# A change to a kernel

A Trainium2 kernel in raw Bass. Each change is traced through the code before it is run; then its result is given, and at the end why.

## The inputs

From the reference program:

~~~python
D_MODEL = 1024
BATCH = 1
SEQ = 512
DEPTH = 2
N_MIXERS = 2
N_HEADS = 16
HEAD_DIM = D_MODEL // N_HEADS
CONV_WIDTH = 3
BRANCHES = ((128, 1), (512, 4), (2048, 16))
NUM_BUCKETS = 32
MAX_DISTANCE = 2048
D_FF = ((8 * D_MODEL // 3 + 255) // 256) * 256
EPS = 1e-6
NEG_INF = -1e30
N_MIXERS_2 = 4
EXPAND = 2
D_INNER = EXPAND * D_MODEL
SSD_HEAD_DIM = 64
SSD_HEADS = D_INNER // SSD_HEAD_DIM
SSD_GROUPS = 8
SSD_HPG = SSD_HEADS // SSD_GROUPS
SSD_STATE = 128
SSD_CONV = 5
SSD_CHUNK = 128
SSD_CONV_DIM = D_INNER + 2 * SSD_GROUPS * SSD_STATE
SSD_PROJ = D_INNER + SSD_CONV_DIM + 2 * SSD_HEADS
GLA_HEADS = 4
GLA_DK = D_MODEL // 2 // GLA_HEADS
GLA_DV = D_INNER // GLA_HEADS
GLA_RANK = 16
GLA_NORMALIZER = 16.0
GLA_CHUNK = 64
GLA_QK = GLA_HEADS * GLA_DK
GLA_PROJ = 2 * GLA_QK + 2 * D_INNER + 2 * GLA_RANK
HY_ORDER = 2
HY_SHORT = 3
HY_EMB = 33
HY_BANDS = (HY_EMB - 1) // 2
HY_FFN = 64
HY_INNER = 2
HY_FAST_PCT = 0.3
HY_SLOW_PCT = 1.5
HY_TARGET = 1e-2
ML_HEADS = 4
def setup_inputs(seed=0):
    out = dict(first_inputs(seed))
    for name, value in second_inputs(seed + 1).items():
        if name != "x":
            out[name + "_2"] = value
    return out
def setup_inputs(seed=0):
    import zlib
    import numpy as np
    out = dict(_drawn_inputs(seed))
    spreads = {}
    factors = {'ssd_d_2': 6.162,
     'ssd_gnorm_2': 3.195,
     'gla_norm_2': 3.527,
     'gla_b_gate_2': 8.0,
     'gla_onorm_2': 18.215,
     'final_norm_2': 8.001}
    for name, (base, spread) in spreads.items():
        noise = np.random.default_rng([zlib.crc32(name.encode()), seed]).standard_normal(out[name].shape)
        drawn = base * np.exp(spread * noise) if base else spread * noise
        out[name] = jnp.asarray(drawn.astype(out[name].dtype))
    for name, factor in factors.items():
        out[name] = (out[name] * factor).astype(out[name].dtype)
    return out
~~~

## The kernel

This version passes the check below. Parts that the changes do not touch are left out, as marked.

~~~python
from contextlib import ExitStack, contextmanager
import concourse.bass as bass
import numpy as np
from concourse import mybir
F32 = mybir.dt.float32
F32R = mybir.dt.float32r
I32 = mybir.dt.int32
ALU = mybir.AluOpType
ACT = mybir.ActivationFunctionType
AX_X = mybir.AxisListType.X
ds = bass.ds
P = 128
SEQ = 512
NT = SEQ // P
# ... lines 15 to 23 left out
SSD_HEADS = 32
# ... lines 25 to 51 left out
U_SSD, U_SSD_OUT = 108, 132
U_GQK, U_GV, U_GLA_OUT = 140, 144, 160
U_END = 168
SSD_UNITS = [("x", 0), ("bc", 0)]
# ... lines 56 to 58 left out
UNIT_OF = {u: U_SSD + n for n, u in enumerate(SSD_UNITS)}
# ... lines 60 to 131 left out
def build(nc, A, out, stop=None):
# ... lines 133 to 138 left out
    with ExitStack() as ctx:
# ... lines 140 to 142 left out
        def S(name):
            if name not in sems:
                sems[name] = ctx.enter_context(nc.semaphore(name))
            return sems[name]
        bank = [ctx.enter_context(nc.psum_tensor(f"bank{i}", [P, 512], F32)) for i in range(8)]
# ... lines 148 to 158 left out
        rstd = sb("rstd", [P, SEQ])
# ... lines 160 to 214 left out
        def tapcol(tap, k):
            return vecT[:, ds(TAP + 32 * tap + k, 1)]
        def sq2(k):
            return tile(m_ffn[1]["f1sil"], k % 2) if k else rstd[:, :]
        def v3(ap, a):
            return ap.rearrange("p (a b) -> p a b", a=a)
        def bc(ap, n):
# ... lines 222 to 259 left out
        def conv_tile(g, q):
            return tile(m_ssd["xc"], q) if q < 3 else m_ssd[f"xC{g % 2}"][:, :]
# ... lines 262 to 264 left out
            return tile(m_ssd["MT"], n % 3)
# ... lines 266 to 268 left out
        DTH = 2 * SSD_HEADS
        def headed(name, k=0):
            return m_ssd[name][0:DTH, SEQ * k:SEQ * (k + 1)]
        def dirs_of(ap):
            return (ap[0:SSD_HEADS], ap[SSD_HEADS:DTH])
        def last_of(ap, d):
            at = (P - 1) * (1 - d)
            return v3(dirs_of(ap)[d], NT)[:, :, at:at + 1]
        def in_bank(g, q):
            return bank[q if g == 0 else q % 2]
# ... lines 279 to 292 left out
        mm = S("mm")
# ... lines 294 to 298 left out
        MID, LAST_NORM = 4, 6
# ... lines 300 to 305 left out
        def _(sp):
# ... lines 307 to 337 left out
            taps = A["ssd_conv_w_2"][0].rearrange("a (r p) -> (a r) p", p=P)
            sp.dma_start(m_in["vrows"][:, P:2 * P], taps[0:P]).then_inc(S("vec_in"), 16)
            sp.dma_start(m_in["vrows"][0:32, 2 * P:3 * P], taps[P:160]).then_inc(S("vec_in"), 16)
# ... lines 341 to 378 left out
            if on("ssd"):
                W = A["ssd_w_in_2"][0]
                def decay_rows(n):
# ... lines 382 to 384 left out
                    for d in range(2):
                        src = bass.AP(tensor=cums.tensor, offset=(SSD_HEADS * d + HPG * g) * SEQ + P * c, ap=[[0, P], [SEQ, HPG], [1, P]])
                        sp.dma_start(v3(m_ssd[f"rows{n % 2}{d}"][:, :], HPG), src).then_inc(S(f"row_in{n % 2}"), 16)
                def cums_out():
                    sp.wait_ge(S("cum_ready"), 1)
                    sp.dma_start(cums, m_ssd["stt"][0:DTH, 0:SEQ]).then_inc(S("cums_out"), 16)
# ... lines 391 to 429 left out
        def _(pool):
# ... lines 431 to 458 left out
            def coupled(n):
# ... lines 460 to 470 left out
                pool.tensor_tensor(coupling(n), coupling(n), acc[:, :], ALU.add).then_inc(S("p_ready"), 1)
# ... lines 472 to 510 left out
        def _(act):
            chain = Chain(act, S("act_chain"))
            def high(n, s, k=None):
                act.wait_ge(raw_full[s], 32 * (n // 2 + 1 if k is None else k))
                if not isinstance(n, int) or n >= 2:
                    act.wait_ge(mm, 2 * (n - 1))
                w = unit_width(n)
                act.activation(whi[s][:, 0:w], raw[s][:, 0:w], ACT.Copy).then_inc(w_hi, 1)
# ... lines 519 to 531 left out
            def copy(dst, src, sem, scale=1.0):
                act.activation(dst, src, ACT.Copy, scale=scale).then_inc(sem, 1)
# ... lines 534 to 550 left out
            def spread(j):
                act.wait_ge(S("spread"), j + 1)
                copy(rstd[:, :], bank[7][:, :], S("rstd_ready"))
# ... lines 554 to 559 left out
            copy(vecT[:, 0:first], bank[7][:, 0:first], S("vec_ready"))
# ... lines 561 to 564 left out
            for k in range(KT):
                act.wait_ge(S("x_turn"), k + 1)
                copy(tile(hHi, k), bank[k][:, :], S("h_hi"), scale=gain(0, k))
# ... lines 568 to 574 left out
            copy(vecT[:, first:NVEC], bank[4][:, first:NVEC], S("vec_ready"))
            copy(vecT[:, TAP:TAP + 192], bank[4][:, TAP:TAP + 192], S("vec_ready"))
            spread(0)
            if on("attn"):
                act.wait_ge(S("toe_mm"), 2)
                copy(m_toe["toe"][:, 0:SEQ], bank[5][0:HEADS, :], S("toe_ready"))
                copy(m_toe["toe"][:, SEQ:640], bank[6][0:HEADS, 0:P], S("toe_ready"))
# ... lines 582 to 585 left out
            for i in range(2):
                for s in range(2):
                    ahead(U_CONV_B, i, s)
                    for b in range(2):
                        k = 4 * i + 2 * s + b
                        act.wait_ge(S("y_mixed"), k + 1)
                        copy(tile(m_conv["yHi"], k), t32[k % 2][:, :], S("y_hi"))
# ... lines 593 to 603 left out
            def ffn(j, u_up, u_down):
# ... lines 605 to 617 left out
                def next_square(i):
                    if j == 0:
                        split_square(2, i)
                    else:
# ... lines 622 to 624 left out
                        act.activation(sq2(i), tile(xT, i), ACT.Square, scale=col("final_norm", i)).then_inc(S("sq2_ready"), 1)
# ... lines 626 to 633 left out
            if on("attn"):
# ... lines 635 to 638 left out
                def projected(at):
# ... lines 640 to 642 left out
                    u = UNIT_OF[kind, i]
                    if kind == "tv":
                        act.wait_ge(mm, 2 * u + e + 1)
                        for hf in range(2):
                            t = 2 * e + hf
                            copy(m_att["vtok"][:, DM * t + 256 * i:DM * t + 256 * i + 256], bank[at % 2][:, 256 * hf:256 * hf + 256], S("v_ready"), scale=rcol(2, t))
                    if e:
                        unit_high(u + 2)
                def exponentials(p, hh):
                    prob = m_att[f"prob{p % 2}{hh}"]
                    act.wait_ge(S("scored"), 2 * p + hh + 1)
                    for i in range(NT):
                        reg = slice(64 * i * (i + 1), 64 * (i + 1) * (i + 2))
                        act.activation(prob[:, reg], prob[:, reg], ACT.Exp, bias=ast[:, 16 * hh + 4 + i:16 * hh + 5 + i],
                                       accum_out=ast[:, 16 * hh + 8 + i:16 * hh + 9 + i]).then_inc(S("prob_ready"), 1)
                def turned(p, hh):
# ... lines 659 to 661 left out
                    for n, (at, w, b) in enumerate(((0, 512, 6), (512, 384, 7), (896, 384, 5))):
                        act.wait_ge(S("prob_turned"), 3 * (2 * p + hh) + n + 1)
                        copy(pT[:, at:at + w], bank[b][:, 0:w], S("pt_ready"))
# ... lines 665 to 685 left out
            if on("ssd"):
                m = m_ssd
                act.dma_start(v3(m_ssd["ybuf"][:, 0:SEQ], KT), A["ssd_w_in_2"][0, :, DI + 4096:DI + 4096 + 64].rearrange("(k p) n -> p k n", p=P)).then_inc(S("ssd_in"), 16)
                for k, src in enumerate(("ssd_dt_bias_2", "ssd_a_log_2")):
                    act.dma_start(m_ssd["hcol"][0:DTH, k:k + 1], A[src].rearrange("a d h -> (d h) a")).then_inc(S("ssd_in"), 16)
                act.dma_start(m_ssd["dsk"][:, :], A["ssd_d_2"].broadcast_to([P, 32])).then_inc(S("ssd_in"), 16)
                def unit_high(n):
                    high(n, n % 2)
                def silu(g, q):
# ... lines 695 to 700 stand in the diff
                act.wait_ge(S("mean5_ready"), 1)
                act.activation(rcol(MID, 0, 4, 3), rcol(MID, 0, 4, 3), ACT.Sqrt).then_inc(S("root5_ready"), 1)
                act.wait_ge(S("ssd_in"), 64)
                hcol = m["hcol"][0:DTH, :]
# ... lines 705 to 725 stand in the diff
                    copy(dst, turn_bank(g, b)[:, :], S("xt_ready"))
                def biased(n):
                    g, c = n // NT, n % NT
                    act.wait_ge(S(f"row_in{n % 2}"), 32 * (n // 2 + 1))
                    for d in (1, 0):
# ... lines 731 to 736 left out
                        for h in range(HPG):
                            at = slice(P * h, P * (h + 1))
                            k = 64 * c + SSD_HEADS * d + HPG * g + h
                            ins = act.activation(dst[:, at], rows[:, at], ACT.Identity, bias=m["ncum"][:, k:k + 1])
                    ins.then_inc(S("seg_biased"), 1)
                def skips(g):
# ... lines 743 to 745 left out
                    for h in range(HPG):
                        y, x = (v3(m[name][:, :], NT)[:, :, 64 * h:64 * h + 64] for name in ("ybuf", "xt"))
                        act.activation(y, x, ACT.Copy, scale=m["dsk"][:, HPG * g + h:HPG * g + h + 1]).then_inc(S("skip_ready"), 1)
                def exponential(n):
# ... lines 750 to 752 left out
                    act.activation(weights(n), FB[:, :], ACT.Exp).then_inc(S("ex_ready"), 1)
                def z_silu(g, hf):
                    act.wait_ge(mm, 2 * UNIT_OF["z", g] + hf + 1)
                    if g:
                        act.wait_ge(S("sy_turned"), 2 * g)
                    for e in range(2):
                        act.activation(chunk("szs", 2 * hf + e), z_bank(g, hf)[:, 256 * e:256 * e + 256], ACT.Silu,
                                       scale=rcol(MID, 2 * hf + e, 1, 5)).then_inc(S("sz_ready"), 1)
# ... lines 761 to 769 left out
                def turned_out(g, e):
                    k = 2 * g + e
                    act.wait_ge(S("sy_turned"), k + 1)
                    act.activation(tile(m["sY"], k), sy_bank(g, e)[:, :], ACT.Copy, scale=col("ssd_gnorm_2", k)).then_inc(S("sy_kept"), 1)
# ... lines 774 to 776 left out
                def y_hi(k):
# ... lines 778 to 780 left out
                    copy(tile(m_ssd2["sHi"], k), tile(m["sY"], k), S("sy_hi"))
                def group(g):
                    more = g < LAST_G
                    if g:
# ... lines 785 to 789 left out
                        for b in range(3):
                            token_copy(g, b)
# ... lines 792 to 795 left out
                    if g:
                        unit_high(UNIT_OF["bc", g + 1] if more else U_SSD_OUT)
# ... lines 798 to 802 left out
                    if g == 0:
                        act.activation(m["ecum"][:, :], m["ncum"][:, 0:256], ACT.Exp, scale=-1.0).then_inc(S("decay_kept"), 1)
# ... lines 805 to 808 left out
                    unit_high(UNIT_OF["z", g])
# ... lines 810 to 817 left out
                    unit_high(UNIT_OF["z", g] + 1)
# ... lines 819 to 822 left out
                def last_group(g):
# ... lines 824 to 841 left out
                    unit_high(U_SSD_OUT + 1)
                    for k in range(11, 14):
                        y_hi(k)
                    squares(g, 0)
                    squares(g, 1)
                    group_root(g)
# ... lines 848 to 855 stand in the diff
                act.wait_ge(S("dt_turned"), 4)
                copy(m["wst"][:, :], bank[6][:, 0:256], S("decay_kept"))
# ... lines 858 to 863 stand in the diff
                act.wait_ge(S("decay_kept"), 2)
                biased(0)
                for g in range(SSD_GROUPS):
                    group(g)
                for i in range(4):
                    for s in range(2):
# ... lines 870 to 872 left out
            if on("gla"):
                m = m_gla
                act.wait_ge(res_done, 8 * (R_SSD + 1))
                act.dma_start(v3(m_gla["kg"][:, 0:256], KT), A["gla_w_in_2"][0, :, 1024 + 2 * DI:1024 + 2 * DI + 32].rearrange("(k p) n -> p k n", p=P)).then_inc(S("wgl_in"), 16)
# ... lines 877 to 886 left out
                def value_piece(h, s, hf):
                    use = ("v", h, s, hf)
                    u, (b, at) = UNIT_OF[use[:3]], SIDE[use]
                    act.wait_ge(mm, 2 * u + hf + 1)
                    for e in range(2):
                        t = 2 * hf + e
                        copy(values(h, t)[:, 256 * s:256 * s + 256], bank[b][:, 256 * e:256 * e + 256], S(f"side{b}"), scale=rcol(5, t))
                    if hf:
                        unit_high(u + 2)
                def gate_piece(h, s, hf):
                    use = ("z", h, s, hf)
                    u, (b, at) = UNIT_OF[use[:3]], SIDE[use]
                    act.wait_ge(mm, 2 * u + hf + 1)
                    for e in range(2):
                        z = bank[b][:, 256 * e:256 * e + 256]
                        act.activation(z, z, ACT.Silu, scale=rcol(5, 2 * hf + e)).then_inc(S("gz_ready"), 1)
# ... lines 903 to 910 left out
                def log_gates(h):
# ... lines 912 to 914 left out
                    for d in range(2):
                        b, at = SIDE["gate", h, d]
                        act.wait_ge(S("gate_mm"), 2 * h + d + 1)
                        act.activation(tile(m["lg"], d), bank[b][:, :], ACT.Identity, bias=col("gla_b_gate_2", 4 * d + h)).then_inc(S(f"side{b}"), 1)
# ... lines 919 to 921 left out
                    chain(act.activation(m["diff"][:, :], m["lg"][:, :], ACT.Abs))
                    chain(act.activation(m["diff"][:, :], m["diff"][:, :], ACT.Exp, scale=-1.0))
                    act.activation(m["diff"][:, :], m["diff"][:, :], ACT.Ln, bias=1.0).then_inc(S("lg_log"), 1)
                def gate_factors(h, d):
# ... lines 926 to 928 left out
                    cum = tile(m["kg"], d)
                    at = (GC - 1) * (1 - d)
                    dec = m["gdec"][:, 2 * NGC * (h % 2) + NGC * d:2 * NGC * (h % 2) + NGC * (d + 1)]
                    act.activation(dec.unsqueeze(2), v3(cum, NGC)[:, :, at:at + 1], ACT.Exp, scale=1 / 16).then_inc(S("gdec_ready"), 1)
                    act.activation(decayed_q(h, d), cum, ACT.Exp, scale=1 / 16).then_inc(S("g_exp"), 1)
                    act.activation(tile(m["diff"], d), tile(m["diff"], d), ACT.Exp, scale=1 / 16).then_inc(S("g_exp"), 1)
                    act.wait_ge(S("gdec_ready"), 2 * h + d + 1)
                    act.wait_ge(S("g_exp"), 6 * h + 3 * d + 2)
                    act.activation(cum, cum, ACT.Exp, scale=-1 / 16).then_inc(S("g_exp"), 1)
                def turned_keys(h):
                    for d in range(2):
                        act.wait_ge(S("kd_turned"), 2 * h + d + 1)
                        copy(t32[d][:, :], bank[6 + d][:, :], S("kdt_ready"))
                def keep(h, n):
                    for d in range(2):
                        act.wait_ge(S("go_mm"), 8 * h + 2 * n + d + 1)
                        copy(head_out(h, out_tile(n, d)), bank[2 + d][:, :], S("go_kept"))
# ... lines 946 to 950 left out
                def turned(h, j):
                    b = 4 + j if h >= 2 else SIDE["turn", h, j][0]
                    act.wait_ge(S("gy_turned"), 4 * h + j + 1)
                    act.activation(turned_tile(h, j), v3(bank[b][:, :], NT), ACT.Copy, scale=col("gla_onorm_2", j)).then_inc(S("gy_kept" if h >= 2 else f"side{b}"), 1)
                def y_hi(k):
# ... lines 956 to 961 left out
                    copy(v3(gated_split(k)[0], NT), turned_tile(h, j), S("gy_hi"))
# ... lines 963 to 1003 left out
                act.wait_ge(mm, 2 * UNIT_OF["z", 3, 1] + 2)
# ... lines 1005 to 1010 left out
                for i in range(4):
                    for s in range(2):
# ... lines 1013 to 1016 left out
                        act.activation(tile(xT, k), tile(xT, k), ACT.Copy, scale=gain(LAST_NORM, k)).then_inc(S("x_gained"), 1)
                        if k == 5:
                            for t in range(NT):
                                act.wait_ge(S("out_turned"), t + 1)
                                copy(m_end["otk"][:, DM * t:DM * t + SEQ], bank[2 + t][:, :], S("out_half"))
# ... lines 1022 to 1027 left out
        def _(dve):
            chain = Chain(dve, S("dve_chain"))
            tt, ts, stt3 = dve.tensor_tensor, dve.tensor_scalar, dve.scalar_tensor_tensor
            def low_part(j, k):
                dve.wait_ge(S("h_hi"), 8 * j + k + 1)
                stt3(tile(hLo, k), tile(xT, k), gain(j, k), tile(hHi, k).bitcast(F32), ALU.mult, ALU.subtract).then_inc(h_ready, 1)
            def add_square(j, k):
                if k:
# ... lines 1036 to 1038 left out
                    tt(acc[:, :], acc[:, :], t32[k % 2][:, :], ALU.add).then_inc(S("acc_added"), 1)
# ... lines 1040 to 1045 left out
            def means(j):
                dve.wait_ge(S("sums"), j)
                ts(rcol(j, 0, 4, 0), bank[7][:, 0:4], 1.0 / DM, EPS, ALU.mult, ALU.add).then_inc(S("mean_ready"), 1)
            def scale(j):
# ... lines 1050 to 1052 left out
            def residual(r, q, at, b):
                dve.wait_ge(mm, at)
                x = tile(xT, q)
                tt(x, x, bank[b][:, :], ALU.add).then_inc(res_done, 1)
# ... lines 1057 to 1060 left out
            for k in range(KT):
                dve.wait_ge(S("h_hi"), k + 1)
                stt3(tile(hLo, k), bank[k][:, :], gain(0, k), tile(hHi, k).bitcast(F32), ALU.mult, ALU.subtract).then_inc(h_ready, 1)
# ... lines 1064 to 1069 left out
            dve.memset(v3(cu[:, :], KT)[:, :, 0:2], 0.0).then_inc(S("cu_edge"), 1)
            dve.wait_ge(S("cu_edge"), 1)
            chain(ts(rcol(0, 0, 4, 2), rcol(0, 0, 4, 0), 1.0 / DM, EPS, ALU.mult, ALU.add))
# ... lines 1073 to 1079 left out
            chain(tt(r2, rstd[:, :], rstd[:, :], ALU.mult))
            chain(tt(m_g45[:, 0:KT], vecT[:, VEC["final_norm"]:VEC["final_norm"] + KT], vecT[:, VEC["ssd_norm_2"]:VEC["ssd_norm_2"] + KT], ALU.mult))
            with dve.Fori(0, 4) as i:
                dve.wait_ge(S("cu_done"), 2 * i + 1)
                for b in range(2):
                    dve.wait_ge(mm, 4 * i + b + 1)
                    tt(m_conv[f"c{b}"][:, :], bank[b][:, :], r2, ALU.mult).then_inc(S("c_ready"), 1)
                for b in range(2):
                    dve.wait_ge(mm, 4 * i + b + 3)
# ... lines 1089 to 1092 left out
            def y_low(k):
                dve.wait_ge(S("y_hi"), k + 1)
                tt(tile(m_conv["yLo"], k), t32[k % 2][:, :], tile(m_conv["yHi"], k).bitcast(F32), ALU.subtract).then_inc(S("y_ready"), 1)
            for k in range(KT):
                mix = tile(m_conv["cacc"], k % 2)
                chain(ts(mix, cu[:, 514 * k:514 * k + SEQ], col("conv_kernel", k), None, ALU.mult))
                for j in (1, 2):
                    chain(stt3(mix, cu[:, 514 * k + j:514 * k + j + SEQ], col("conv_kernel", 8 * j + k), mix, ALU.mult, ALU.add))
                chain(tt(mix, mix, rstd[:, :], ALU.mult))
                dve.wait_ge(mm, 2 * U_CONV_B + k + 1)
# ... lines 1103 to 1111 left out
            def ffn(j, u_up, u_down):
                scale(2 * j + 1)
# ... lines 1114 to 1116 left out
                for i in range(FT // 2):
                    for b in range(2):
                        dve.wait_ge(mm, 2 * u_up + 4 * i + b + 1)
                        tt(tile(sil, b), bank[b][:, :], rstd[:, :], ALU.mult).then_inc(S(f"gs_ready{j}"), 1)
                    for b in range(2):
                        dve.wait_ge(mm, 2 * u_up + 4 * i + b + 3)
                        dve.wait_ge(S(f"sil_ready{j}"), 2 * i + b + 1 + 1)
                        chain(tt(t32[b][:, :], bank[2 + b][:, :], tile(sil, b), ALU.mult))
                        chain(tt(t32[b][:, :], t32[b][:, :], rstd[:, :], ALU.mult))
                        chain(dve.tensor_copy(tile(aHi, 2 * i + b), t32[b][:, :]))
                        tt(tile(aLo, 2 * i + b), t32[b][:, :], tile(aHi, 2 * i + b).bitcast(F32), ALU.subtract).then_inc(S(f"a_done{j}"), 1)
                for k in range(KT):
                    residual(2 + 2 * j, k, 2 * u_down + 4 * k + 4, k % 2)
                    next_x(2 if j == 0 else MID, k)
                    if j and k:
# ... lines 1132 to 1134 left out
                        tt(rstd[:, :], rstd[:, :], sq2(k), ALU.add).then_inc(S("acc2_added"), 1)
            if on("ffn0"):
                ffn(0, U_FFN0, U_DOWN0)
            if on("attn"):
                scale(2)
                dve.wait_ge(S("rstd_ready"), 3)
                ast, qk = m_att["ast"], m_att["qk"]
                def projected(at):
# ... lines 1143 to 1145 left out
                    dve.wait_ge(mm, 2 * UNIT_OF[kind, i] + e + 1)
                    src = bank[at % 2]
                    if e == 0:
                        ins = stt3(v3(tile(qk, i), NT)[:, :, ::-1], v3(src[:, :], NT), 64 ** -0.5, v3(rstd[:, :], NT), ALU.mult, ALU.mult)
                    else:
                        ins = tt(tile(qk, KT + i), src[:, :], rstd[:, :], ALU.mult)
                    ins.then_inc(S("qk_ready"), 1)
                def scored(p, part):
# ... lines 1154 to 1159 left out
                    for hh in range(2):
                        for i in ((0, 1), (2,), (3,))[part]:
# ... lines 1162 to 1164 left out
                            dve.tensor_tensor_reduce(m_att[f"prob{p % 2}{hh}"][:, reg], src, m_att[f"G{p % 2}{hh}"][:, SEQ - w:SEQ], 1.0, -3e38,
                                                     ALU.add, ALU.max, ast[:, 16 * hh + i:16 * hh + i + 1]).then_inc(S("part_read"), 1)
                def maxima(p):
                    for hh in range(2):
                        dve.wait_ge(S("part_read"), 8 * p + 7 + hh)
                        ts(ast[:, 16 * hh + 4:16 * hh + 8], ast[:, 16 * hh:16 * hh + 4], -1.0, None, ALU.mult).then_inc(S("scored"), 1)
                def normalise(p, hh):
# ... lines 1172 to 1175 left out
                    for i in range(NT):
                        reg = slice(64 * i * (i + 1), 64 * (i + 1) * (i + 2))
                        ts(prob[:, reg], prob[:, reg], inv[:, i:i + 1], None, ALU.mult).then_inc(S("prob_scaled"), 1)
                def weighed(p):
                    dve.wait_ge(S("pv"), p + 1)
                    o = v3(bank[4][:, :], NT)[:, :, ::-1]
                    oHi, oLo = tile(m_o["oHi"], p), tile(m_o["oLo"], p)
                    chain(dve.tensor_copy(v3(oHi, NT), o))
                    tt(v3(oLo, NT), o, v3(oHi.bitcast(F32), NT), ALU.subtract).then_inc(S("ho_ready"), 1)
# ... lines 1185 to 1205 left out
            if on("ssd"):
# ... lines 1207 to 1213 left out
                chain(ts(c[4], c[3], 1.0 / DM, EPS, ALU.mult, ALU.add))
# ... lines 1215 to 1219 left out
                diagonal(MID, 5).then_inc(S("dg_ready"), 1)
                dve.wait_ge(S("ssd_in"), 64)
                chain(dve.tensor_copy(m["wdtHi"][:, :], m["ybuf"][:, 0:SEQ]))
                tt(m["wdtLo"][:, :], m["ybuf"][:, 0:SEQ], m["wdtHi"][:, :].bitcast(F32), ALU.subtract).then_inc(S("wdt_ready"), 1)
                again = m["CB"][0:DTH, 0:SEQ]
                chain(dve.memset(again, 1.0))
# ... lines 1226 to 1244 stand in the diff
                        ins = stt3(y[:, to:to + w], u[:, frm:frm + w], tapcol(j, ct), y[:, to:to + w], ALU.mult, ALU.add)
# ... lines 1246 to 1251 stand in the diff
                        dve.wait_ge(S("p_ready"), NT * g)
                    for d, mask in enumerate((LE, GE)):
                        tt(v3(tile(m["CB"], d), NT), v3(bank[7][:, :], NT), rep(mask[:, :], NT), ALU.mult).then_inc(S("cb_ready"), 1)
                def normalise(g):
                    ms = stat[:, NT * g:NT * g + NT]
                    dve.wait_ge(S("y_squared"), NT * g + NT)
                    ts(ms, ms, 1.0 / 256, EPS, ALU.mult, ALU.add).then_inc(S("ssq_mean"), 1)
                    dve.wait_ge(S("ssq_root"), g + 1)
                    chain(dve.reciprocal(ms, ms))
                    y = v3(m["szs"][:, :], NT)
                    tt(y, y, bc(ms, 256), ALU.mult).then_inc(S("sy_scaled"), 1)
# ... lines 1263 to 1265 left out
                def states(g):
                    if g:
                        dve.wait_ge(S("y_mm"), NT * g)
                    for step in range(3):
                        new = tile(m["stt"], step)
                        if g == 0 and step == 0:
                            dve.wait_ge(S("cums_out"), 16)
                        if step:
                            chain(tt(dh(new), dh(tile(m["stt"], step - 1)), heads2("etot", step, g), ALU.mult))
                        dve.wait_ge(S("state_mm"), 3 * g + step + 1)
                        inc = bank[4 + step][:, :]
                        (tt(new, new, inc, ALU.add) if step else dve.tensor_copy(new, inc)).then_inc(S("state_ready"), 1)
                        dve.wait_ge(S("state_ready"), 3 * g + step + 1)
                def collect(g, c):
# ... lines 1280 to 1288 left out
                    else:
                        carried = carried_bank(c, dirs[0])
                        chain.note(tt(h4(carried), h4(carried), bc(heads("ecum", c, dirs[0], g), 64), ALU.mult))
                    chain(tt(y, y, intra_bank(c), ALU.add))
                    for n in range(len(dirs)):
                        chain(tt(y, y, carried[:, 256 * n:256 * n + 256], ALU.add))
# ... lines 1295 to 1299 left out
                def y_low(k):
                    dve.wait_ge(S("sy_hi"), k + 1)
                    y = tile(m["sY"], k)
                    tt(tile(m_slo["sLo"], k), y, tile(m_ssd2["sHi"], k).bitcast(F32), ALU.subtract).then_inc(S("sy_lo"), 1)
                def low(n):
# ... lines 1305 to 1307 left out
                    tt(wlo[s][:, :], raw[s][:, :], whi[s][:, :].bitcast(F32), ALU.subtract).then_inc(w_lo, 1)
# ... lines 1309 to 1334 left out
                def group(g):
                    n = NT * g
                    if g == 0:
                        dve.wait_ge(S("x_turned"), 2)
                        taps(1, 0)
# ... lines 1340 to 1343 left out
                    if g:
                        taps(g + 1, 0)
                    least(n + 1)
                    states(g)
                    taps(g + 1, 1)
                    least(n + 2)
                    taps(g + 1, 2)
                    collect(g, 0)
                    least(n + 3)
                    taps(g + 1, 3)
                    collect(g, 1)
                    gate(g, 0)
                    collect(g, 2)
                    collect(g, 3)
                    gate(g, 1)
                    for k in range(KT)[g:g + 1] if g < 6 else (6, 7):
                        if g == 0:
# ... lines 1361 to 1385 stand in the diff
                dve.wait_ge(res_done, 8 * (R_MID + 1))
                for k in range(KT):
                    residual(R_SSD, k, 2 * U_SSD_OUT + 2 * k + 2, (3, 2)[k] if k < 2 else k % 2)
                    next_x(5, k)
            if on("gla"):
                m = m_gla
                scale(5)
# ... lines 1393 to 1397 left out
                tt(m_gl["wglLo"][:, :], m_gla["kg"][:, 0:256], m_gl["wglHi"][:, :].bitcast(F32), ALU.subtract).then_inc(S("wgl_ready"), 1)
                dve.wait_ge(S("wgl_ready"), 1)
                dve.wait_ge(S("rstd_ready"), 6)
                def q_or_k(n):
                    dve.wait_ge(mm, 2 * U_GQK + n + 1)
                    stt3(tile(m["gQK"], n), bank[n % 4][:, :], 1.0 if n % 2 else P ** -0.5, rstd[:, :], ALU.mult, ALU.mult).then_inc(S("gqk_free"), 1)
# ... lines 1404 to 1406 left out
                tt(m["glT"][0:2 * RANK, :], bank[4][0:2 * RANK, :], rstd[0:2 * RANK, :], ALU.mult).then_inc(S("glT_ready"), 1)
# ... lines 1408 to 1411 left out
                chain(dve.memset(v3(acc[:, :], NGC)[:, :, 0:1], 0.0))
                def cumulate(h):
                    lg2 = m["lg"][:, :]
                    dve.wait_ge(S("lg_log"), h + 1)
                    chain(stt3(lg2, lg2, 0.0, m["diff"][:, :], ALU.min, ALU.subtract))
                    if h:
                        dve.wait_ge(S("gatt_mm"), h)
                    for d in range(2):
                        lg, cum, diff = (tile(m[name], d) for name in ("lg", "kg", "diff"))
                        if d == 0:
                            chain(dve.tensor_tensor_scan(cum, acc[:, :], lg, 0.0, ALU.mult, ALU.add))
                        else:
                            chain(dve.tensor_tensor_scan(cum[:, ::-1], acc[:, :], lg[:, ::-1], 0.0, ALU.mult, ALU.add))
                        at = (GC - 1) * (1 - d)
                        last = v3(cum, NGC)[:, :, at:at + 1].broadcast_to([P, NGC, GC])
                        tt(v3(diff, NGC), last, v3(cum, NGC), ALU.subtract).then_inc(S("gcum"), 1)
# ... lines 1428 to 1433 left out
                def spans(h):
                    dve.wait_ge(S("gatt_mm"), h + 1)
                    for d in range(2):
                        dec = decays(h, d)
                        for ap, second in ((tile(m["diff"], d), d), (decayed_q(h, d), 1 - d)):
                            part = half_tiles(ap, second)
                            tt(part, part, bc(dec[:, 1 - second::2], GC), ALU.mult).then_inc(S("span_ready"), 1)
                    dec = m["gdec"][:, 2 * NGC * (h % 2):2 * NGC * (h % 2 + 1)]
                    tt(m["tdec"][:, 2 * NT * (h % 2):2 * NT * (h % 2 + 1)], dec[:, 0::2], dec[:, 1::2], ALU.mult).then_inc(S("span_ready"), 1)
                def attention(h):
# ... lines 1444 to 1447 left out
                    for t in range(NT):
# ... lines 1449 to 1451 left out
                        chain(tt(att[:, P * t:P * (t + 1)], m["attF"][:, :], m["attB"][:, :], ALU.add))
                    dve.sem_inc(S("att_ready"), 1)
                def states(h, n):
# ... lines 1455 to 1457 left out
                    for d in range(2):
# ... lines 1459 to 1462 left out
                        if n:
                            ins = stt3(new, state(d, t), tile_decay(h, d, t), inc, ALU.mult, ALU.add)
# ... lines 1465 to 1467 left out
                def add(h, n):
                    dve.wait_ge(S("go_kept"), 4 * h + 4)
                    for d in range(2):
                        dve.wait_ge(S("go_mm"), 8 * h + 2 * n + d + 1)
                        o = head_out(h, out_tile(n, d))
                        tt(o, o, bank[2 + d][:, :], ALU.add).then_inc(S("go_added"), 1)
# ... lines 1474 to 1484 left out
                def y_low(k):
                    dve.wait_ge(S("gy_hi"), k + 1)
                    hi, lo = gated_split(k)
                    tt(v3(lo, NT), turned_tile(k // 4, k % 4), v3(hi, NT).bitcast(F32), ALU.subtract).then_inc(S("gy_lo"), 1)
                def head(h):
                    for n in range(NT):
# ... lines 1491 to 1508 left out
                        if n >= 2:
                            add(h, n)
                def head_mean(h):
                    dve.wait_ge(S("go_squared"), 4 * h + 4)
                    ms = stat[:, 4 * h:4 * h + 4]
                    ts(ms, ms, 1.0 / 512, EPS, ALU.mult, ALU.add).then_inc(S("gsq_mean"), 1)
# ... lines 1515 to 1539 left out
            for t in range(NT):
                half = m_end["otk"][:, DM * t:DM * t + SEQ]
                ts(half, half, rcol(LAST_NORM, t), None, ALU.mult).then_inc(S("out_scaled"), 1)
        @block.tensor
        def _(pe):
            def mark(ins):
                ins.then_inc(mm, 1)
# ... lines 1547 to 1688 left out
            if on("attn"):
                qk = m_att["qk"]
                def projected(at, between=None):
                    kind, i, e = ATT_PIECES[at]
                    u = UNIT_OF[kind, i]
# ... lines 1694 to 1805 left out
            if on("ssd"):
                m = m_ssd
                def project(g, q, normed=None):
                    n = UNIT_OF["x" if q < 2 else "bc", g]
# ... lines 1810 to 1815 left out
                    mark(chan(in_bank(g, q)[:, :], n % 2, pair(q % 2), hHi, hLo, range(KT), normed=normed))
                def z_half(g, hf):
                    if hf == 0:
                        unit(UNIT_OF["z", g])
# ... lines 1820 to 1824 left out
                    mark(tokens(UNIT_OF["z", g] % 2, hf, z_bank(g, hf)))
# ... lines 1826 to 1829 left out
                for k in range(KT):
                    x, w = slice(SEQ * k, SEQ * (k + 1)), slice(DTH * k, DTH * (k + 1))
                    ins = product(bank[4][0:DTH, :], m["wdtHi"][:, w], m["wdtLo"][:, w], hHi[:, x], hLo[:, x], k == 0, k == KT - 1)
# ... lines 1833 to 1840 left out
                def to_tokens(dst, src):
                    for c in range(NT):
                        ins = pe.transpose(dst[:, DTH * c:DTH * (c + 1)], src[:, P * c:P * (c + 1)], ident[0:DTH, 0:DTH])
                    return ins
                xc, bt, xt = m["xc"], m["bt"], m["xt"]
                BT = tile(xc, 2)
                def turn_x(g):
                    pe.wait_ge(S("xc_ready"), 4 * g + 2)
                    if g:
# ... lines 1850 to 1856 stand in the diff
                            for q in range(2):
                                c = 2 * b + e
                                ins = pe.transpose(turn_bank(g, b)[:, 256 * e + P * q:256 * e + P * (q + 1)], xc[:, SEQ * q + P * c:SEQ * q + P * (c + 1)], ident[:, :])
                        ins.then_inc(S("x_turned"), 1)
                def turn_bc(g):
                    if g == 0:
# ... lines 1863 to 1870 left out
                    CT = conv_tile(g, 3)
# ... lines 1872 to 1896 left out
                def chunk_out(g, c):
# ... lines 1898 to 1907 left out
                    for d in range(2):
                        step = 2 - c if d else c - 1
                        if 0 <= step < 3:
                            pe.matmul(carried_bank(c, d), conv_tile(g, 3)[:, P * c:P * (c + 1)], m["stt"][:, SEQ * step + 256 * d:SEQ * step + 256 * d + 256],
# ... lines 1912 to 1917 left out
                def group(g):
                    if g:
                        turn_x(g)
# ... lines 1921 to 1948 left out
                def last_group(g):
                    turn_x(g)
# ... lines 1951 to 1976 left out
                    out_low(1, range(14))
                    for k in range(2):
                        if k:
                            unit(U_SSD_OUT + 1)
                            out_low_weight(1, range(14))
                        for j in range(14, IT):
# ... lines 1983 to 1990 stand in the diff
                pe.wait_ge(S("ws_made"), 1)
# ... lines 1992 to 1997 stand in the diff
                sHi, sLo = m_ssd2["sHi"], m_slo["sLo"]
                pe.wait_ge(w_hi, U_SSD_OUT + 3)
                for j in range(IT):
                    w = slice(P * j, P * (j + 1))
                    pe.matmul(out_bank(2)[:, :], whi[0][:, w], tile(sHi, j), start=j == 0, stop=False)
                    pe.matmul(out_bank(2)[:, :], whi[0][:, w], tile(sLo, j), start=False, stop=False)
# ... lines 2004 to 2014 left out
            if on("gla"):
# ... lines 2016 to 2038 left out
                def projected(kind, h, s, hf, between=None):
                    u = UNIT_OF[kind, h, s]
# ... lines 2041 to 2176 left out
~~~

## The check

Each version is built for the chip and then run in the instruction-level simulator with its race detector on. The run must end, and the outputs must be finite and agree with the reference within bounds. A version can fail by a data race, a semaphore race, a deadlock, NaN or inf, wrong values, a read of memory that it has not written, or a refusal by the build. The simulator fills memory that was never written with NaN and refuses most reads of bytes that still belong to an earlier tile.

## Change 1, to the kernel above

~~~diff
--- before.py
+++ after.py
@@ -695,6 +695,10 @@
                     ct = 2 * g + q if q < 2 else (16 if q == 2 else 24) + g
                     act.wait_ge(S("tap_done"), 4 * g + q + 1)
                     act.activation(conv_tile(g, q), conv_tile(g, q), ACT.Silu, bias=tapcol(5, ct)).then_inc(S("xc_ready"), 1)
+                def tap_mid(g, q):
+                    ct = 2 * g + q if q < 2 else (16 if q == 2 else 24) + g
+                    act.wait_ge(S("tap_scaled"), 4 * g + q + 1)
+                    act.activation(conv_tile(g, q), in_bank(g, q)[:, :], ACT.Copy, scale=tapcol(2, ct)).then_inc(S("tap_mid"), 1)
                 unit_high(U_SSD + 1)
                 act.wait_ge(S("mean_ready"), MID + 1)
                 act.activation(rcol(MID, 0, 4, 0), rcol(MID, 0, 4, 0), ACT.Sqrt).then_inc(S("root_ready"), 1)
@@ -705,21 +709,30 @@
                 act.activation(hcol[:, 1:2], hcol[:, 1:2], ACT.Exp).then_inc(S("decay_exp"), 1)
                 spread(MID)
                 act.wait_ge(S("dt_pre"), 1)
-                dtT, tmp, cum, wsT = headed("MT", 0), headed("MT", 1), headed("stt", 0), headed("stt", 2)
-                chain(act.activation(tmp, dtT, ACT.Abs, bias=hcol[:, 0:1]))
+                dt4, tmp, cum, wsT = bank[4][0:DTH, :], headed("MT", 1), headed("stt", 0), headed("stt", 2)
+                chain(act.activation(tmp, dt4, ACT.Abs, bias=hcol[:, 0:1]))
                 chain(act.activation(tmp, tmp, ACT.Exp, scale=-1.0))
+                tap_mid(0, 0)
                 act.activation(tmp, tmp, ACT.Ln, bias=1.0).then_inc(S("dt_log"), 1)
                 unit_high(UNIT_OF["x", 1])
+                tap_mid(0, 1)
                 act.wait_ge(S("spread4"), 1)
                 copy(m["r4"][:, :], bank[6][:, :], S("r4_ready"))
+                act.wait_ge(S("dt_made"), 1)
+                copy(headed("MT", 0), dt4, S("dt_kept"))
                 for q in range(2):
                     silu(0, q)
+                tap_mid(0, 2)
                 unit_high(UNIT_OF["bc", 1])
                 act.wait_ge(S("cum_ready"), 1)
                 for d in range(2):
                     act.activation(dirs_of(m["hcol"][:, 4:8])[d].unsqueeze(2), last_of(cum, d), ACT.Exp).then_inc(S("decay_exp"), 1)
-                act.wait_ge(S("ws_diff"), 2)
-                act.activation(wsT, wsT, ACT.Exp).then_inc(S("decay_exp"), 1)
+                for d in range(2):
+                    for c in range(NT):
+                        ins = act.activation(v3(dirs_of(wsT)[d], NT)[:, c, :], v3(dirs_of(cum)[d], NT)[:, c, :], ACT.Exp, scale=-1.0,
+                                             bias=last_of(cum, d)[:, c, :])
+                ins.then_inc(S("decay_exp"), 1)
+                tap_mid(0, 3)
                 def token_copy(g, b):
                     act.wait_ge(S("x_turned"), 3 * g + b + 1)
                     dst = m["bt"][:, :] if b == 2 else m["xt"][:, 512 * b:512 * b + 512]
@@ -848,8 +861,6 @@
                     for e in range(2):
                         turned_out(g, e)
                         y_hi(14 + e)
-                for b in range(2):
-                    token_copy(0, b)
                 act.wait_ge(S("dt_turned"), 2)
                 copy(m["dt"][:, :], bank[5][:, 0:256], S("decay_kept"))
                 copy(m["ncum"][:, 0:256], bank[5][:, 256:512], S("decay_kept"), scale=-1.0)
@@ -858,6 +869,8 @@
                 for d in range(2):
                     to, frm = (ap.rearrange("p (c d h) -> p c d h", c=NT, d=2)[:, :, d, :] for ap in (m["etot"][:, :], bank[6][:, 256:512]))
                     copy(to, frm[:, ::-1, :] if d else frm, S("decay_kept"))
+                for b in range(2):
+                    token_copy(0, b)
                 silu(0, 2)
                 token_copy(0, 2)
                 silu(0, 3)
@@ -1226,19 +1239,23 @@
                 chain(dve.memset(v3(again, NT)[:, :, 0:1], 0.0))
                 dve.wait_ge(S("dt_mm"), 1)
                 dve.wait_ge(S("rstd_ready"), MID + 1)
-                dtT, tmp, laT, cum, wsT = headed("MT", 0), headed("MT", 1), headed("MT", 2), headed("stt", 0), headed("stt", 2)
+                tmp, laT, cum, wsT = headed("MT", 1), headed("MT", 2), headed("stt", 0), headed("stt", 2)
                 hcol = m["hcol"][0:DTH, :]
-                tt(dtT, bank[4][0:DTH, :], rstd[0:DTH, :], ALU.mult).then_inc(S("dt_pre"), 1)
+                dt4 = bank[4][0:DTH, :]
+                tt(dt4, dt4, rstd[0:DTH, :], ALU.mult).then_inc(S("dt_pre"), 1)
                 dve.wait_ge(S("spread"), MID + 1)
                 diagonal(MID).then_inc(S("dg4_ready"), 1)
                 def taps(g, q):
                     ct = 2 * g + q if q < 2 else (16 if q == 2 else 24) + g
                     y = conv_tile(g, q)
-                    n = 4 * g + q
                     dve.wait_ge(mm, 2 * UNIT_OF["x" if q < 2 else "bc", g] + q % 2 + 1)
                     u = in_bank(g, q)
                     chain(tt(u[:, :], u[:, :], rstd[:, :], ALU.mult))
                     chain(ts(y, u[:, :], tapcol(2, ct), None, ALU.mult))
+                    taps_beside(g, q)
+                def taps_beside(g, q):
+                    ct = 2 * g + q if q < 2 else (16 if q == 2 else 24) + g
+                    y, u = conv_tile(g, q), in_bank(g, q)
                     for j in (0, 1, 3, 4):
                         to, frm = max(2 - j, 0), max(j - 2, 0)
                         w = SEQ - to - frm
@@ -1246,6 +1263,13 @@
                         if j < 4:
                             chain(ins)
                     ins.then_inc(S("tap_done"), 1)
+                def tap_scale(g, q):
+                    dve.wait_ge(mm, 2 * UNIT_OF["x" if q < 2 else "bc", g] + q % 2 + 1)
+                    u = in_bank(g, q)
+                    tt(u[:, :], u[:, :], rstd[:, :], ALU.mult).then_inc(S("tap_scaled"), 1)
+                def tap_rest(g, q):
+                    dve.wait_ge(S("tap_mid"), 4 * g + q + 1)
+                    taps_beside(g, q)
                 def masks(g):
                     dve.wait_ge(S("cb_mm"), g + 1)
                     if g:
@@ -1361,25 +1385,28 @@
                             dve.wait_ge(S("r4_ready"), 1)
                         x = tile(xT, k)
                         stt3(x, x, col("final_norm", k), m["r4"][:, :], ALU.mult, ALU.mult).then_inc(res_done, 1)
-                taps(0, 0)
+                tap_scale(0, 0)
+                tap_scale(0, 1)
+                tap_rest(0, 0)
                 dve.wait_ge(S("dt_log"), 1)
-                chain(ts(dtT, dtT, hcol[:, 0:1], 0.0, ALU.add, ALU.max))
-                chain(tt(dtT, dtT, tmp, ALU.add))
+                chain(ts(dt4, dt4, hcol[:, 0:1], 0.0, ALU.add, ALU.max))
+                tt(dt4, dt4, tmp, ALU.add).then_inc(S("dt_made"), 1)
+                dve.wait_ge(S("dt_made"), 1)
                 dve.wait_ge(S("decay_exp"), 1)
-                chain(ts(laT, dtT, hcol[:, 1:2], -1.0, ALU.mult, ALU.mult))
-                taps(0, 1)
+                chain(ts(laT, dt4, hcol[:, 1:2], -1.0, ALU.mult, ALU.mult))
+                tap_rest(0, 1)
+                tap_scale(0, 2)
                 for d in range(2):
                     way = slice(None, None, -1 if d else 1)
                     chain(dve.tensor_tensor_scan(dirs_of(cum)[d][:, way], dirs_of(again)[d], dirs_of(laT)[d][:, way], 0.0, ALU.mult, ALU.add))
                 dve.sem_inc(S("cum_ready"), 1)
-                for d in range(2):
-                    tt(v3(dirs_of(wsT)[d], NT), last_of(cum, d).broadcast_to([SSD_HEADS, NT, P]), v3(dirs_of(cum)[d], NT), ALU.subtract).then_inc(S("ws_diff"), 1)
+                tap_scale(0, 3)
+                tap_rest(0, 2)
                 dve.wait_ge(S("decay_exp"), 3)
                 tt(v3(m["back"][0:DTH, 0:256], NT), rep(ident[0:DTH, 0:DTH], NT), bc(m["hcol"][0:DTH, 4:8], DTH), ALU.mult).then_inc(S("et_spread"), 1)
                 dve.wait_ge(S("decay_exp"), 4)
-                tt(wsT, wsT, dtT, ALU.mult).then_inc(S("ws_made"), 1)
-                for q in range(2, 4):
-                    taps(0, q)
+                tt(wsT, wsT, dt4, ALU.mult).then_inc(S("ws_made"), 1)
+                tap_rest(0, 3)
                 for g in range(LAST_G):
                     group(g)
                 last_group(LAST_G)
@@ -1850,7 +1877,8 @@
                         pe.wait_ge(S("tap_done"), 4 * g + 4)
                         pe.wait_ge(S("y_bank_free"), NT * g - 1)
                     else:
-                        pe.wait_ge(S("dt_pre"), 1)
+                        pe.wait_ge(S("dt_kept"), 1)
+                        pe.wait_ge(S("ws_made"), 1)
                         pe.wait_ge(S("rstd_ready"), MID + 1)
                     for b in range(2):
                         for e in range(2):
@@ -1983,8 +2011,8 @@
                             out_high(k, (j,))
                             out_low_weight(k, (j,))
                             mark(out_low(k, (j,)))
-                turn_x(0)
                 pe.wait_ge(S("cum_ready"), 1)
+                pe.wait_ge(S("dt_kept"), 1)
                 to_tokens(bank[5][:, 0:256], headed("MT", 0)).then_inc(S("dt_turned"), 1)
                 to_tokens(bank[5][:, 256:512], headed("stt", 0)).then_inc(S("dt_turned"), 1)
                 pe.wait_ge(S("r4_ready"), 1)
@@ -1992,6 +2020,7 @@
                 to_tokens(bank[6][:, 0:256], headed("stt", 2)).then_inc(S("dt_turned"), 1)
                 pe.wait_ge(S("et_spread"), 1)
                 pe.matmul(bank[6][:, 256:512], ones[0:DTH, :], m["back"][0:DTH, 0:256], start=True, stop=True).then_inc(S("dt_turned"), 1)
+                turn_x(0)
                 for g in range(LAST_G):
                     group(g)
                 last_group(LAST_G)
~~~

### Trace

1. Hunks in diff order.
   - ACT: new `tap_mid(g, q)` waits `tap_scaled`, reads `in_bank`, writes `conv_tile`, increments `tap_mid`.
   - ACT: dt stays in `bank[4][0:64]`. `tap_mid(0, 0..3)` are inserted. A copy of dt4 to `headed("MT", 0)` increments `dt_kept`. wsT now comes from eight Exp activations with a bias, and `ws_diff` is gone.
   - ACT: both `token_copy(0, b)` move below the `decay_kept` copies.
   - DVE: dt4 is scaled in place. `taps` is split into `taps_beside`, `tap_scale` and `tap_rest`.
   - DVE main order: tap pieces are interleaved, `dt_made` is new, and laT and wsT take dt4 from PSUM.
   - PE: `turn_x(0)` waits `dt_kept` and `ws_made` instead of `dt_pre`, and moves after the three `to_tokens` calls and the matmul. The first transpose also waits `dt_kept`.

2. Tap counts. DVE calls `tap_scale` in the order 0, 1, 2, 3, so `tap_scaled` is 1, 2, 3, 4. ACT calls `tap_mid` in the same order and waits for 1, 2, 3, 4. `tap_rest` runs 0, 1, 2, 3, waits `tap_mid` 1..4 and raises `tap_done` to 1..4. `silu(0, q)` waits `tap_done` q+1. Later groups call `taps`, whose values use only `tap_done`; 4g+q+1 still fits, with four increments per group.

3. Tap data. DVE writes bank q in place, ACT reads it after `tap_scaled`, and DVE touches it again only after `tap_mid`. While ACT reads bank 0, DVE may write bank 1, which is another bank. `conv_tile` gets its first write from ACT, then DVE adds taps 0, 1, 3, 4, then ACT applies silu. Every handover has a semaphore. Could ACT write `xc` earlier than old readers of those bytes allow? `tap_scaled` is raised at the DVE point where `taps` began before, so the earlier DVE waits carry over. The values match: Copy with a per-partition scale equals the former `ts` with tap 2.

4. Softplus. ACT waits `dt_pre`, takes Abs from bank 4 (a legal PSUM read) into MT 1, then Exp, each under `chain`. `tap_mid(0, 0)` falls between Exp and Ln on other bytes. DVE rewrites dt4 only after `dt_log` = 1, when Abs is done. `ts(dt4, dt4, hcol, 0.0, ...)` has one PSUM tensor input, and `tt(dt4, dt4, tmp)` has one PSUM and one SBUF. The Trainium skill's PSUM page allows at most one tensor input from PSUM; laT and wsT keep to that too. All writes there are fp32.

5. Bank 4 after `dt_made`. ACT does `copy(headed("MT", 0), dt4, S("dt_kept"))` after `dt_made` = 1. DVE, after the same value and `decay_exp` = 1, does `ts(laT, dt4, ...)`. Does anything order these? No: both read partitions 0 to 63 of bank 4 and may overlap. Neither changes the bytes, so no value depends on their order. The Trainium skill's PSUM page says that on the chip two engines reading one bank and quadrant together raise `PSUM_COLLISION`. Whether the simulator's detector reports two reads is not shown; by the usual meaning a race needs a write. This stays an open risk. DVE's last read of dt4, for wsT, waits `decay_exp` 4, which ACT raises after the copy, so that pair is ordered.

6. wsT. `decay_exp`: hcol's Exp gives 1, the two chunk-end Exps give 2 and 3, and the last of the eight gives 4. Values: exp(-cum + last), for d = 0 with column 127 and for d = 1 with column 0 of each chunk, as the removed subtraction had. Shapes: [32, 128] in and out, bias [32, 1], start partition 0 or 32. cum is complete at `cum_ready`, which ACT waits for. The increment sits on the last of eight ACTIVATEs; the skill calls the ScalarE queue strict FIFO, and `biased` uses the same form. No `ws_diff` wait remains in the printed lines.

7. Progress by hand.
   - DVE: `dt_pre`; `tap_scale` 0 and 1 (PE projections of unit U_SSD, whose high part precedes `dt_pre`'s wait on ACT); waits `tap_mid` 1.
   - ACT: Abs, Exp, `tap_mid` 1, `dt_log` 1. DVE goes on to `dt_made` and laT. ACT does `unit_high` for x 1 (mm ≥ 2*(U_SSD+1), so unit x 0 finished), `tap_mid` 2, r4, `dt_kept`, then silu 0.
   - DVE: `tap_rest(0, 1)`, which releases silu 1; `tap_scale(0, 2)`, which releases `tap_mid` 3; the scans; `cum_ready`; `tap_scale(0, 3)`; `tap_rest(0, 2)`.
   - ACT: `unit_high` for bc 1 needs mm for unit bc 0 only. Then `cum_ready`, `decay_exp` to 4, `tap_mid` 4. DVE: `et_spread`, `ws_made`, `tap_rest(0, 3)`.
   - PE: `cum_ready`, `dt_kept`, `r4_ready`, `ws_made`, `et_spread`, then `turn_x(0)` with `xc_ready` 2. ACT waits `dt_turned` 2 and 4 and then `x_turned`. No cycle.

8. `turn_x(0)` banks. The definition of `turn_bank` is left out. The old order ran these transposes straight before writes of banks 5 and 6 with no wait on their copies, and the old waits were `dt_pre` and `rstd_ready`, which guard banks 4 and 7. On that reading `dt_kept` and `ws_made` cover both engines' last uses of bank 4. ACT copies in the PE's new order, so moving both sides together keeps `x_turned` and `xt_ready` counts.

9. MT lifetimes. MT 0 is written by ACT after `dt_made` and read by PE after `dt_kept`. ACT's later Exp into `weights(n)` follows its `dt_turned` waits. MT 1 is last read before `dt_made`, MT 2 before `cum_ready`, and ACT passed both. stt 0 and 2 keep their former readers, and the PE read of stt 2 stands behind `ws_made`.

10. Weighing. Values, counts and progress close. The riskiest new access is the ACT copy of bank 4 beside DVE's laT read: for data it is closed by `dt_made`, after which nobody writes until `dt_kept` and `ws_made`, but as a bank conflict of two reads it is not closed. If the detector counts reads against reads, a data race comes first. The likelier forecast is a pass.

Verdict before the run: it passes the check (chance of passing: 66 in 100).

### Result

The version failed with a data race.

~~~text
PsumBankConflict: PSUM bank conflict (core 0): DVE READ(bank4) and the earlier Activation READ(bank4) both use PSUM bank 4, partitions 0-31, and nothing orders them: the earlier instruction is Activation instruction #405 and engine DVE is only synchronized with Activation instructions through #401.
Prior Instruction I-2271 : ACT Activation wait:S[dt_made]>=1 out=[dt.float32@MT_set:[[1536, 64], [1, 512]]] in=[dt.float32@bank4_set:[[512, 64], [1, 512]], 0, 1, 0] func=ActivationFunctionType.Copy  update:S[dt_kept]++1
Current Instruction I-5051 : DVE TensorScalarPtr wait:S[decay_exp]>=1 out=[dt.float32@MT_set+1024:[[1536, 64], [1, 512]]] in=[dt.float32@bank4_set:[[512, 64], [1, 512]], dt.float32@hcol_set+1:[[8, 64], [1, 1]], -1] op0=AluOpType.mult reverse0=False op1=AluOpType.mult reverse1=False apply_transpose=False is_tensor_scalar_addr=False is_scalar_tensor_tensor=False is_tensor_tensor_scan=False negate_second_output=False  update:S[dve_chain]++1
~~~

## Trying a fix

Step 5 found this conflict and left it open: ACT #405 is the `dt_kept` copy, and DVE's `laT` instruction, synchronized only through #401, reads bank 4 beside it. Making DVE wait for `dt_kept` before `laT` orders the two reads.

~~~diff
--- before.py
+++ after.py
@@ -1393,4 +1393,5 @@
                 tt(dt4, dt4, tmp, ALU.add).then_inc(S("dt_made"), 1)
                 dve.wait_ge(S("dt_made"), 1)
+                dve.wait_ge(S("dt_kept"), 1)
                 dve.wait_ge(S("decay_exp"), 1)
                 chain(ts(laT, dt4, hcol[:, 1:2], -1.0, ALU.mult, ALU.mult))
~~~

The wait puts `laT` after ACT's copy; the `wsT` read already followed it through `decay_exp`. Before that copy ACT needs `tap_scaled` 2, `spread4` and `dt_made`, none of which waits for `laT`, so no cycle is expected. `dt_kept` has one increment, so no count changes. What remains is a fault hidden behind this one, most likely in the moved `turn_x(0)` and token copies, whose bank definitions are left out. A pass is likelier. Chance of passing: 79 in 100.

The patched version passed the check.

The pass confirms that ordering the two reads of bank 4 removes the conflict, and the patch cures it; the patched version was not run on a chip. It gives up the overlap of `laT` with the copy, and `laT` now also follows the `r4` copy that ACT issues first. The forecast's list of what ACT needs is incomplete: `unit_high(UNIT_OF["x", 1])` also waits for `raw_full` and `mm`.

## Why change 1 failed

The deciding rule is that two engines may not use one PSUM bank and quadrant unordered, reads against reads included; the Trainium skill's PSUM page states it. Before the change ACT did not read dt from bank 4: DVE put it in `headed("MT", 0)`, so the later readers of that buffer met in SBUF.

On a chip (not run) an overlap would be harmful: the page reports `PSUM_COLLISION`, status 1004, and mostly wrong data for colliding readers, ScalarE against VectorE reads included.

The trace in hindsight. Step 5 found the exact pair and then misjudged it. It cited the page's collision rule, yet said "Neither changes the bytes, so no value depends on their order" and "by the usual meaning a race needs a write". The same page says colliding readers mostly get wrong data, so the order does matter for values. Step 10 carried this on: "for data it is closed by `dt_made`" is false, and the open conflict was ranked below a pass. The printed lines sufficed: both engines pass `dt_made` 1, and neither then waits for the other's read of bank 4; ACT raises `tap_mid` 1, `dt_log` 1 and `decay_exp` 1, the ACT counts that DVE waits for here, before it issues its copy.

Step 8's "On that reading `dt_kept` and `ws_made` cover both engines' last uses of bank 4" holds for dt4, but it leans on banks inferred for `turn_bank`, whose definition is not printed. The trace named no second fault, and the run of the patched version showed none.

Step 3 also says that `tap_scaled` is raised "at the DVE point where `taps` began before". That is true of `tap_scale(0, 0)` only: `tap_scale(0, 1)` now stands before the `dt_log` wait, and `tap_scale(0, 2)` and `tap_scale(0, 3)` stand before the `decay_exp` 3 wait, all earlier than the old `taps` calls. The patched version keeps these places and passes, so no fault came of it.

Step 9's "stt 0 and 2 keep their former readers" is false as well. DVE's subtraction, which read `stt` 0, is gone, and ACT's eight Exp activations read `stt` 0 in its place; ACT now only writes `stt` 2, where its old Exp also read it. `cum_ready` and `decay_exp` 4 order these accesses, so no fault came of that either.

To carry over. When two engines use one PSUM bank and quadrant, two reads and different columns included, treat the accesses as a conflict unless one is ordered after the other's completion. One semaphore value that both wait for does not order them.
